# A change to a kernel

A Trainium2 kernel in raw Bass. Each change is traced through the code before it is run; then its result is given, and at the end why.

## The inputs

From the reference program:

~~~python
D_MODEL = 1024
BATCH = 1
SEQ = 512
DEPTH = 2
GRID_W = 64
EPS = 1e-6
Q_BLOCK = 128
ROPE_THETA = 10000.0
NEG_INF = -1e30
N_GROUPS = 4
GROUP_WIDTH = D_MODEL // N_GROUPS
MIX_WIDTH = N_GROUPS * GROUP_WIDTH
D_FF = 256 * ((8 * D_MODEL // 3 + 255) // 256)
NA_HEAD_DIM = 64
NA_HEADS = GROUP_WIDTH // NA_HEAD_DIM
NA_KH = 8
NA_KW = 16
MLA_HEADS = 4
MLA_V = GROUP_WIDTH // MLA_HEADS
MLA_NOPE = 64
MLA_ROPE = 32
MLA_Q_RANK = D_MODEL // 4
MLA_KV_RANK = D_MODEL // 8
DIFF_HEADS = 4
DIFF_V = GROUP_WIDTH // DIFF_HEADS
DIFF_QK = DIFF_V // 2
GQA_HEADS = 4
GQA_KV_HEADS = 2
GQA_DIM = GROUP_WIDTH // GQA_HEADS
T5_BUCKETS = 32
T5_MAX_DIST = 128
A_IN = 3 * NA_HEADS * NA_HEAD_DIM
B_IN = MLA_Q_RANK + MLA_KV_RANK + MLA_ROPE
C_IN = 3 * DIFF_HEADS * DIFF_V
D_IN = (GQA_HEADS + 2 * GQA_KV_HEADS) * GQA_DIM
IN_WIDTH = A_IN + B_IN + C_IN + D_IN
IN_SPLITS = [A_IN, A_IN + B_IN, A_IN + B_IN + C_IN]
DEPTH_2 = 1
D_MIX = D_MODEL
D_GROUP = D_MIX // 4
HEAD_DIM = 64
def setup_inputs(seed=0):
    out = dict(first_inputs(seed))
    for name, value in second_inputs(seed + 1).items():
        if name != "x":
            out[name + "_2"] = value
    return out
def setup_inputs(seed=0):
    import zlib
    import numpy as np
    out = dict(_drawn_inputs(seed))
    spreads = {}
    factors = {'na_q_norm': 2.801,
     'na_k_norm': 3.006,
     'mla_q_lat_norm': 3.06,
     'mla_q_norm': 3.273,
     'mla_k_norm': 2.911,
     'diff_q_norm': 3.804,
     'diff_k_norm': 3.815,
     'gqa_q_norm': 3.039,
     'b_forget_2': 46.28,
     'rwkv_w2_2': 8.0,
     'rwkv_a0_2': 4.501,
     'rwkv_a2_2': 4.441,
     'rwkv_ln_g_2': 5.867,
     'rwkv_ln_b_2': 8.0,
     'lru_conv_b_2': 4.053,
     'lru_b_a_2': 64.0,
     'lru_b_x_2': 50.524}
    for name, (base, spread) in spreads.items():
        noise = np.random.default_rng([zlib.crc32(name.encode()), seed]).standard_normal(out[name].shape)
        drawn = base * np.exp(spread * noise) if base else spread * noise
        out[name] = jnp.asarray(drawn.astype(out[name].dtype))
    for name, factor in factors.items():
        out[name] = (out[name] * factor).astype(out[name].dtype)
    return out
~~~

## The kernel

This version passes the check below. Parts that the changes do not touch are left out, as marked.

~~~python
from contextlib import ExitStack
import numpy as np
import concourse.bass as bass
from concourse import mybir
F32 = mybir.dt.float32
F32R = mybir.dt.float32r
ALU = mybir.AluOpType
ACT = mybir.ActivationFunctionType
AX = mybir.AxisListType
P = 128
D = 1024
S = 512
# ... lines 13 to 18 left out
KD = D // P
KF = F // P
T = S // P
HEADS = 4
HD = G // HEADS
NA_KH, NA_KW = 8, 16
NOPE, ROPE = 64, 32
QKD = NOPE + ROPE
Q_RANK, KV_RANK = D // 4, D // 8
DQK = HD // 2
# ... lines 29 to 38 left out
PW = 256
# ... lines 40 to 42 left out
N_FFN = 2 * N_HALF
IN_BLOCKS = [[(NA_QK, 2 * PW)], [(GQ_QK, 2 * PW)], [(C_Q, B_IN)], [(DF_QK, 2 * PW)], [(NA_V, PW), (DF_V, PW)]]
IN_WIDTH = [sum(w for _, w in pieces) for pieces in IN_BLOCKS]
assert sum(IN_WIDTH) == IN_W and G == PW == Q_RANK and max(IN_WIDTH) == 2 * PW
N_IN = 2 * len(IN_BLOCKS)
N_PROJ = N_IN * T
N_COPY = len(IN_BLOCKS) * T
KB = KD // 2
PAN_IN = N_FFN
PAN_LAT = PAN_IN + N_IN
PAN_OUT = PAN_LAT + 1
PAN_FFN2 = PAN_OUT + D // PW
N_PAN = PAN_FFN2 + N_FFN
assert KH % 2 and KD % 2 == 0
# ... lines 57 to 64 left out
for _name, _n in (("mla_q_norm", QKD), ("mla_k_norm", QKD), ("gqa_q_norm", HD), ("gqa_k_norm", HD),
                  ("diff_lambda", 4 * DQK), ("lambda_init", 1), ("one_less_init", 1)):
    ROWS[_name] = sum(n for _, n in ROWS.values()), _n
N_ROWS = sum(n for _, n in ROWS.values())
SEGS = [(NA_QK, 0, 8, HD), (C_Q, 8, 1, Q_RANK), (C_Q + Q_RANK, 9, 1, KV_RANK), (DF_QK, 10, 16, DQK),
# ... lines 70 to 73 left out
def attention_pairs():
    tiles = range(T)
    na, mla = ([(m, i, (h, h + 1)) for h in (0, 2) for i in tiles] for m in ("na", "mla"))
    gqa = [("gqa", i, (h, h + 2)) for h in (0, 1) for i in tiles]
    diff = [("diff", i, (2 * h, 2 * h + 1)) for h in range(HEADS) for i in tiles]
    pairs = list(na)
    for n in range(2 * T):
        pairs += [diff[n], gqa[n]]
    rest, last = diff[2 * T:], list(mla)
# ... lines 83 to 86 left out
PAIRS = attention_pairs()
N_P = len(PAIRS)
DIFF = [p for p, x in enumerate(PAIRS) if x[0] == "diff"]
MIXERS = ["na", "gqa", "diff", "mla"]
MIX_AT = {"na": 0, "mla": 1, "diff": 2, "gqa": 3}
TILE_END = {m: [max(p for p, x in enumerate(PAIRS) if x[0:2] == (m, i)) for i in range(T)] for m in MIXERS}
FIRST = {m: min(p for p, x in enumerate(PAIRS) if x[0] == m) for m in MIXERS}
RING = 3
TURN_LAG, MIX_LAG = 2, 3
OUT_SPLIT = N_P - 3
GN_ROOT, GN_SCALE, GN_TURN = MIX_LAG + 1, MIX_LAG + 2, MIX_LAG + 4
GROUPS = {"na": SEGS[0:1], "gqa": SEGS[4:5], "lat": SEGS[1:3], "diff": SEGS[3:4]}
# ... lines 99 to 112 stand in the diff
N_TURNED = len(TURNS)
TURN_FREED = {"up": "up", "na": "turn", "lat": "turn", "diff": "turn", "gqa": "turn", "mla": "turn"}
N_TP = sum(TURN_FREED.get(k) == "turn" for k, _, _ in TURNS)
TURNS_BY_STEP = {}
for _n, (_, _, _at) in enumerate(TURNS):
# ... lines 118 to 124 stand in the diff
    return k if rest == 0 and 0 <= k < n else None
def turn_at(kind, j):
    return [x[0:2] for x in TURNS].index((kind, j))
def turns_freed(n):
    kinds = [TURN_FREED.get(k, "y") for k, _, _ in TURNS[0:n + 1]]
    return kinds[n], kinds.count(kinds[n])
def turn_bank(n):
    kind, j, _ = TURNS[n]
    return {"na": j % 2, "lat": j % 2, "diff": j % 2, "y diff": 1 - j, "y mla": 1 - j}.get(kind, 1)
# ... lines 134 to 157 left out
IN2_STEPS = [(n, kind, at, t) for n, (kind, at) in enumerate(IN2_KINDS)
             for t in range({"tok": T, "lora": 1}.get(kind, 2))]
# ... lines 160 to 164 left out
LORA_STEP = next(m for m, x in enumerate(IN2_STEPS) if x[1] == "lora")
def in2_step(kind, at, t=1):
    return next(m for m, x in enumerate(IN2_STEPS) if x[1:] == (kind, at, t))
# ... lines 168 to 199 left out
def at_layer(l, per_layer, n):
    return l * per_layer + n
# ... lines 202 to 207 left out
def build_program(nc, A, out):
    ctx = ExitStack()
    with ctx:
# ... lines 211 to 221 left out
        h_hi = sb("h_hi", [P, KD, S], F32R)
        h_lo_at = place[0]
        h_lo = sb("h_lo", [P, KD, S], F32R)
# ... lines 225 to 262 left out
        total = sb("total", [P, 8])
        share = sb("share", [P, 8])
        ratio = sb("ratio", [P, 1])
        lam = sb("lam", [P, 4])
        junk = sb("junk", [P, G])
        gain_rope = sb("gain_rope", [P, 2, T, 2 * ROPE])
        rope_ms = sb("rope_ms", [P, T])
# ... lines 270 to 277 stand in the diff
        mix_rows = mixed[:, :, :, :].rearrange("p a t n -> p (a t n)").rearrange("p (j s) -> p j s", j=4)
        silu, hid_full = probs, probsT
        x_gain = mix_rows[:, 0:2, :]
        sq_sum, rstd = mix_rows[:, 2, :], mix_rows[:, 3, :]
        sq_row, diag = probs, probsT[:, 0, :]
        sq_next, sq_next_row = rstd, probsT
# ... lines 284 to 292 left out
        assert KEY_ROPE + T * ROPE <= KF * S
# ... lines 294 to 298 left out
        banks = ctx.enter_context(nc.psum_tensor("bank", [P, 8 * S], F32))
        bank = [banks[:, b * S:(b + 1) * S] for b in range(8)]
# ... lines 301 to 310 left out
        def value_half(mixer, h):
            return {"na": h % 2, "diff": h // 2 % 2, "gqa": h // 2, "mla": 1}[mixer] * HD
        def pair_probs(p):
            if p % RING == 2:
                return late_hi if p < FIRST["diff"] else qk_T[:, KF - 2:KF]
# ... lines 316 to 318 left out
        def mix_of(mixer):
            if mixer == "gqa":
                return spare_hi[:, 2:4].rearrange("p a s -> p (a s)").rearrange("p (t n) -> p t n", t=T)
            return mixed[:, mixer == "diff"]
        def mix_gain(mixer, j):
            return col("diff_subln") if mixer == "diff" else col(mixer + "_beta", j)
# ... lines 325 to 365 left out
        y_split = sem("y_split")
        y_free = sem("y_free")
# ... lines 368 to 373 left out
        proj_copied = sem("proj_copied")
# ... lines 375 to 379 left out
        turned = sem("turned")
# ... lines 381 to 389 left out
        probs_ready = sem("probs_ready")
# ... lines 391 to 398 left out
        out_done = sem("out_done")
# ... lines 400 to 543 left out
        def parts(at, k, n, a=0):
            return [w[:, at, a:a + k * n].rearrange("p (k n) -> p k n", k=k) for w in (w_hi, w_lo)]
# ... lines 546 to 549 left out
        def slot(l, i):
            return at_layer(l, N_PAN, i) % 2
# ... lines 552 to 565 left out
        def _(sp):
# ... lines 567 to 572 left out
            def take(l, i, more=0):
                sp.wait_ge(split_ready[slot(l, i)], used(l, i, more) + 1)
# ... lines 575 to 580 left out
            def load_down(l, f, i, half, d, more=0):
                take(l, i, more)
                w = w_down[f][l].rearrange("(k p) n -> p k n", p=P)
                for a, b in ((0, KH // 2), (KH // 2, KH)):
                    sp.dma_start(raw[:, slot(l, i), a * P:b * P].rearrange("p (k n) -> p k n", k=b - a),
                                 w[:, half * KH + a:half * KH + b, bass.ds(d * P, P)]).then_inc(raw_loaded[slot(l, i)], 16)
            def load_columns(l, i, w, pieces, k0=0, kn=KD):
# ... lines 588 to 591 left out
                for a, m in pieces:
                    step = kn // 2 if len(pieces) == 1 else kn
                    for k in range(0, kn, step):
                        sp.dma_start(to[:, k:k + step, o:o + m], k_rows(w, l)[:, k0 + k:k0 + k + step, a:a + m])\
                            .then_inc(raw_loaded[slot(l, i)], 16)
# ... lines 597 to 615 left out
            for l in range(DEPTH):
# ... lines 617 to 621 left out
                sp.dma_start(uq, k_rows(A["mla_w_uq"], l)).then_inc(raw_loaded[slot(l, PAN_LAT)], 16)
                sp.dma_start(ukv, A["mla_w_ukv"][l]).then_inc(raw_loaded[slot(l, PAN_LAT)], 16)
# ... lines 624 to 665 left out
        def _(pe):
# ... lines 667 to 684 left out
            def spread_roots(n, both):
                pe.wait_ge(diag_ready, n + 1)
                for b, d in ((MISC + 1, diag), (MISC, diag_in)) if both else ((MISC + 1, diag),):
                    for t in range(T):
                        cut = slice(t * P, (t + 1) * P)
# ... lines 690 to 705 left out
            def split(l, i, more=0):
                pe.wait_ge(split_ready[slot(l, i)], used(l, i, more) + 2)
            def gate_up(l, i, b, g, more=0, ready=None, between=None):
                split(l, i, more)
                pe.wait_ge(pair_free, g + 1)
                for j in range(2):
                    last = product(bank[2 * b + j][:, :], w_parts(slot(l, i), KD, P, slice(None), j * D), h_parts(), KD,
                                   ready if j == 0 else None)
                    if j == 0 and between is not None:
                        between()
                last.then_inc(gate_up_done, 1)
            def first_gate_up():
# ... lines 718 to 720 left out
                product(bank[0][:, :], w_parts(0, KD, P, slice(None)), h_parts(), KD, 0)
                split(0, 0)
                pe.wait_ge(x_copied_dve, 1)
                product(bank[1][:, :], w_parts(0, KD, P, slice(None), D), h_parts(), KD).then_inc(gate_up_done, 1)
# ... lines 725 to 727 left out
            def down(l, i, b, d, hid_count, more=0):
                split(l, i, more)
                pe.wait_ge(down_added, d + 1)
                product(bank[MIXED + b][:, :], w_parts(slot(l, i), KH, P, slice(None)),
                        [lambda k, x=x: x[:, k, :] for x in (hid_hi, hid_lo)], KH, hid=hid_count).then_inc(down_done, 1)
            def ffn(l, f):
                c = 0 if f == 1 else 2
                for half in range(2):
                    first, g = ffn_first(f, half), hid_at(l, f, half)
                    if half == 0:
# ... lines 738 to 742 left out
                        spread_roots(q, next_ is not None)
# ... lines 744 to 753 left out
            def project(l):
                for n in range(N_IN):
                    i, w, (block, part) = PAN_IN + n, IN_WIDTH[n // 2], divmod(n, 2)
                    for t in range(T):
                        if n == NA_TURN_PANEL + t // 2:
                            turn(l, t)
                        if n == LAT_TURN_PANEL + t // 2:
# ... lines 761 to 766 stand in the diff
                        product(bank[t][:, 0:w], h_parts(slice(t * P, (t + 1) * P), part * KB),
                                w_parts(slot(l, i), KB, w, slice(None)), KB,
                                operand(l, 1) + part * KB if block == 0 and t == 0 else None,
                                begin=(part == 0), end=(part == 1)).then_inc(proj_done, 1)
                        if m == 2:
                            sums_of_squares(norm_at(l, MIX_NORM))
            def turn(l, n):
                kind, t, _ = TURNS[n]
                behind = turn_behind(n)
                if behind is not None:
                    freed, count = turns_freed(behind)
                    pe.wait_ge({"turn": turn_copied, "up": up_copied, "y": y_split}[freed],
                               at_layer(l, {"turn": N_TP, "up": 2 * T, "y": 2 * len(MIXERS)}[freed], count))
                if kind in ("y diff", "y mla") and turn_bank(n) == 0:
                    pe.wait_ge(mix_taken, at_layer(l, N_P, N_P))
                b = bank[MISC + turn_bank(n)]
                if kind == "up":
                    latents_up(l, b, *divmod(t, 2)).then_inc(turned, 1)
                    return
                if kind in GROUPS:
                    order = list(GROUPS).index(kind)
                    pe.wait_ge(prepared, at_layer(l, (len(GROUPS) + 2) * T, order * T + t + 1))
                    a, m = GROUPS[kind][0][0], {"lat": 3, "gqa": 3}.get(kind, 4)
                    parts = [proj[:, t, a + j * P:a + (j + 1) * P] for j in range(m)]
                elif kind == "mla":
                    pe.wait_ge(prepared, at_layer(l, (len(GROUPS) + 2) * T, len(GROUPS) * T + t + 1))
                    a = (MQ_AT, MK_AT)[t % 2]
                    parts = [proj[:, t // 2, a + h * QKD:a + (h + 1) * QKD] for h in range(HEADS)]
                else:
                    mixer = MIXERS.index(kind[2:])
                    pe.wait_ge(gn_scaled, at_layer(l, len(MIXERS), mixer + 1))
                    parts = [mix_of(kind[2:])[:, i, t * P:(t + 1) * P] for i in range(T)]
                for j, part in enumerate(parts):
                    last = pe.transpose(b[0:part.shape[1], j * P:(j + 1) * P], part, ident[:, :])
                last.then_inc(turned, 1)
            def latents_up(l, b, t, j):
                if t == 0 and j == 0:
                    pe.wait_ge(raw_loaded[slot(l, PAN_LAT)], (used(l, PAN_LAT) + 1) * 32)
                    pe.wait_ge(turn_copied, at_layer(l, N_TP, turns_freed(turn_at("diff", T - 1))[1]))
# ... lines 806 to 808 left out
                for k in range(2):
                    last = pe.matmul(b[:, 0:HEADS * QKD], lat_T[k][:, t * P:(t + 1) * P], uq[:, k, :],
                                     start=(k == 0), stop=(k == 1))
                return last
            def operands(l, mixer, h, i):
                cut = slice(i * P, (i + 1) * P)
# ... lines 815 to 823 stand in the diff
            def values(mixer, h, t):
                a = {"na": NA_V + h // 2 * P, "diff": DF_V + h // 4 * P, "gqa": GQ_V, "mla": KV_AT + h * P}[mixer]
                return proj[:, t, a + value_half(mixer, h):a + value_half(mixer, h) + HD]
            def weigh(to, share, value, begin, end):
                for half in range(2):
# ... lines 829 to 837 stand in the diff
                            pe.wait_ge(probs_ready, at_layer(l, 2 * N_P, 2 * (p - 1)))
                        if p == FIRST[mixer]:
                            last = turn_at(mixer, 2 * T - 1 if mixer == "mla" else T - 1)
                            pe.wait_ge(turn_copied, at_layer(l, N_TP, turns_freed(last)[1]))
                        for j, h in enumerate(heads):
                            q, k = operands(l, mixer, h, i)
                            pe.matmul(bank[SCORE + 2 * (p % 2) + j], q, k, start=True, stop=True).then_inc(scores_done, 1)
                    p = step - TURN_LAG
                    if 0 <= p < N_P:
                        single = PAIRS[p][0] == "diff"
                        if single:
                            pe.wait_ge(pair_ready, at_layer(l, len(DIFF), DIFF.index(p) + 1))
                        else:
                            pe.wait_ge(probs_ready, at_layer(l, 2 * N_P, 2 * (p + 1)))
                        if p:
                            pe.wait_ge(probsT_ready, at_layer(l, N_P, p))
# ... lines 854 to 859 left out
                    if 0 <= p < N_P:
                        pe.wait_ge(probsT_ready, at_layer(l, N_P, p + 1))
                        if p:
                            pe.wait_ge(mix_taken, at_layer(l, N_P, p))
                        else:
                            pe.wait_ge(turn_copied, at_layer(l, N_TP, turns_freed(turn_at("diff", T - 1))[1]))
                        mixer, i, heads = PAIRS[p]
                        for j in (1,) if mixer == "diff" else (0, 1):
                            for t in range(T):
                                o = j * P + value_half(mixer, heads[j])
                                last = weigh(bank[PAIR_MIXED][:, o:o + HD], pair_probsT(p)[:, j, t * P:(t + 1) * P],
                                             values(mixer, heads[j], t), t == 0, t == T - 1)
# ... lines 872 to 905 stand in the diff
                    if d % 2 == 0:
                        split(l, PAN_OUT + d // 2)
                    pe.wait_ge(out_added, at_layer(l, KD, d - 3))
                    products(d, range(KD), True, True)
            def out2_product(d, ks, terms, begin=False, end=False):
                i = slot(DEPTH, PAN2_OUT + d * P // PW)
                hi, lo = parts(i, KD, PW)
                cut = slice(d % 2 * P, (d % 2 + 1) * P)
                for k in ks:
                    for w, h in [((hi, h_hi), (hi, h_lo), (lo, h_hi))[n] for n in terms]:
                        last = pe.matmul(out2_bank(d), w[:, k, cut], h[:, k, :], start=begin and k == ks[0] and h is h_hi and w is hi,
                                         stop=end and k == ks[-1] and w is lo)
                return last
            for l in range(DEPTH):
# ... lines 920 to 926 stand in the diff
                    if t == 0:
                        split(DEPTH, n)
                    if m == PE_BESIDE["gates"][0]:
                        pe.wait_ge(small_loaded, 16 * 10)
                    if m >= 4:
                        if m - 4 in IN2_TOK:
                            pe.wait_ge(in2_tok, IN2_TOK.index(m - 4) + 1)
                        else:
                            pe.wait_ge(in2_feat, IN2_FEAT.index(m - 4) + 1)
                    ready = OPERAND_2 if m == 0 else None
                    if kind == "tok":
                        last = product(bank[m % 4][:, 0:G], h_parts(slice(t * P, (t + 1) * P)),
                                       w_parts(slot(DEPTH, n), KD, G, slice(None)), KD, ready)
                    else:
                        last = product(bank[m % 4][:, :], w_parts(slot(DEPTH, n), KD, P if kind == "lora" else G,
                                                                  slice(t * P, (t + 1) * P)), h_parts(), KD, ready)
# ... lines 943 to 948 left out
            def turn_tokens(n, parts, b):
                for j, part in enumerate(parts):
                    last = pe.transpose(bank[b][:, j * P:(j + 1) * P], part, ident[:, :])
                last.then_inc(turn2, 1)
            def lru_gate_products(ct):
# ... lines 954 to 957 left out
                for g, name in enumerate(("w_a", "w_x")):
                    for par in range(2):
                        rows_ = slice(par * HD, (par + 1) * HD)
# ... lines 961 to 963 left out
            def rwkv_rates(ct):
# ... lines 965 to 969 left out
                cut = slice(ct * P, (ct + 1) * P)
                for g in range(2):
                    rows_ = slice(g * RW_LORA, (g + 1) * RW_LORA)
                    last = pe.matmul(bank[MISC + g][:, :], small("lora_w")[rows_, cut], rw_lora[rows_, :],
# ... lines 974 to 1009 left out
            def fox():
                pe.wait_ge(in2_tok, len(IN2_TOK))
                pe.wait_ge(in2_feat, len(IN2_FEAT))
                for step in range(N_FOX + 3):
                    u = step
                    if u < N_FOX:
                        pair, i = FOX_UNITS[u]
                        n, cut = (i + 1) * P, slice(i * P, (i + 1) * P)
# ... lines 1018 to 1050 left out
            def stick():
                for step in range(N_STICK + 2):
# ... lines 1053 to 1093 left out
                    if step in (1, 2):
                        j = step - 1
                        pe.wait_ge(gated, 1)
                        if j:
                            pe.wait_ge(y_split, at_layer(DEPTH, 2 * len(MIXERS), 1))
# ... lines 1099 to 1101 left out
            def rwkv_turn(m):
                t, second = divmod(m, 2)
                cut = slice(t * P, (t + 1) * P)
# ... lines 1105 to 1110 left out
            def rwkv_pairs(e, right, b):
                for ci in range(2):
                    for pair in range(2):
                        for half in range(2):
                            t0 = (2 * e + ci) * P + half * HD
                            cut, rows_ = slice(t0, t0 + HD), slice(half * HD, (half + 1) * HD)
# ... lines 1117 to 1251 left out
            early, late = [0, 1, 2, 3, 6, 7], [4, 5]
            pe.wait_ge(lru_done, 2)
            pe.wait_ge(y_split, at_layer(DEPTH, 2 * len(MIXERS), 4))
            pe.wait_ge(hi_ready[slot(DEPTH, PAN2_OUT)], used(DEPTH, PAN2_OUT) + 1)
# ... lines 1256 to 1263 left out
            pe.wait_ge(y_split, at_layer(DEPTH, 2 * len(MIXERS), 6))
# ... lines 1265 to 1274 left out
            def turn_out(half):
                pe.wait_ge(y_scaled, (half + 1) * KD // 2)
                for t in range(T):
# ... lines 1278 to 1280 left out
                    if half and b in OUT_BANKS[0]:
                        pe.wait_ge(y_copied[0], OUT_BANKS[0].index(b) + 1)
# ... lines 1283 to 1289 left out
        def _(act):
            def split(l, i, n, more=0):
                at = slot(l, i)
                act.wait_ge(raw_loaded[at], (used(l, i, more) + 1) * 32)
                act.copy(w_hi[:, at, 0:n], raw[:, at, 0:n]).then_inc(hi_ready[at], 1)
# ... lines 1295 to 1303 left out
            def first_part(first, k, x):
                act.wait_ge(gain_ready, first + k + 1)
                act.copy(h_hi[:, k, :], x).then_inc(h_hi_ready, 1)
# ... lines 1307 to 1313 left out
            def norm_root(n, next_=None):
                act.preload_act_table_set("natural_log_exp_and_others")
                act.wait_ge(mean_ready, n + 1)
                inverse_root((rstd_tok if next_ is None else rstd_x)[:, :], mean_sq[:, :]).then_inc(rstd_ready, 1)
# ... lines 1318 to 1323 left out
            def hid_part(g, b, at):
                act.wait_ge(hid_whole, g + 1)
                act.copy(hid_hi_flat[:, at], hid_full[:, b, :]).then_inc(hid_hi_ready, 1)
# ... lines 1327 to 1332 left out
            def ffn(l, f):
                for half in range(2):
# ... lines 1335 to 1338 left out
                    def tile(j, i, next_):
                        at = bass.ds(i * (2 * S) + j * S, S) if i is not None else slice(j * S, (j + 1) * S)
                        turn_ = 0 if i is None else i * 2
                        more = 0 if i is None else i
# ... lines 1343 to 1375 left out
            def project(l):
                norm_root(norm_at(l, MIX_NORM))
                act.drain()
                for n in range(N_IN):
                    block, part = divmod(n, 2)
                    for t in range(T):
                        if n == NA_TURN_PANEL + t // 2:
                            turn_copy(l, t)
                        if n == LAT_TURN_PANEL + t // 2:
                            turn_copy(l, T + t)
                    for g in GROUPS:
# ... lines 1387 to 1392 stand in the diff
                            last = act.activation(proj[:, t, a:a + w], bank[t][:, o:o + w], ACT.Copy, scale=rstd_tok[:, t:t + 1])
                            o += w
                        last.then_inc(proj_copied, 1)
                    if n + 2 < N_IN:
                        act.wait_ge(proj_done, at_layer(l, N_PROJ, (n + 1) * T))
                        split(l, PAN_IN + n + 2, KB * IN_WIDTH[(n + 2) // 2])
                    for g in GROUPS:
                        if n == GROUP_PANEL[g]:
                            squares(l, g)
            def out_splits(l, first, done, count, after, finish):
                for c in range(2, D // PW + (2 if after is None else 1)):
                    if c < D // PW or after is not None:
                        act.wait_ge(done, count + (c - 1) * (PW // P))
                        split(l, first + c if c < D // PW else after + c - D // PW, PAN)
                    for j in range(PW // P):
                        finish((c - 2) * (PW // P) + j)
            def ffn2_operand(l):
                for k in range(KD):
                    if k < KD - 1:
                        act.wait_ge(y_free, at_layer(l, KD - 1, k + 1))
                    else:
                        act.wait_ge(out_done, at_layer(l, KD, KD))
# ... lines 1415 to 1419 left out
            def squares(l, g):
                order = list(GROUPS).index(g)
# ... lines 1422 to 1427 left out
            def seg_roots(l, g):
                order = list(GROUPS).index(g)
                act.wait_ge(seg_mean, at_layer(l, len(GROUPS), order + 1))
                inverse_root(group_of(seg_rs, g), group_of(seg_ms, g)).then_inc(seg_root, 1)
            def turn_copy(l, n):
                kind, t, _ = TURNS[n]
                act.wait_ge(turned, at_layer(l, N_TURNED, n + 1))
                whole = bank[MISC + turn_bank(n)]
                if kind == "up":
                    t, j = divmod(t, 2)
                    a, w = ((MQ_AT, HEADS * QKD), (KV_AT, HEADS * P))[j]
                    act.copy(proj[:, t, a:a + w], whole[:, 0:w])
                    if t >= 2:
                        act.wait_ge(lat_summed, at_layer(l, T, t - 1))
                    x, to = whole[:, 0:w], lat_squares(t, j)
                    if j:
                        x = x.rearrange("p (h n) -> p h n", h=HEADS)[:, :, 0:NOPE]
                        to = to.rearrange("p (h n) -> p h n", h=HEADS)
                    act.activation(to, x, ACT.Square).then_inc(up_copied, 1)
                    return
                b = whole[:, :].rearrange("p (j s) -> p j s", j=4)
                cut = slice(t * P, (t + 1) * P)
                if kind == "lat":
                    for j in range(2):
# ... lines 1452 to 1464 stand in the diff
            def attention(l):
                act.wait_ge(lam_dots, at_layer(l, 1, 1))
                act.activation(lam[:, 0:2], lam[:, 0:2], ACT.Exp).then_inc(lam_exps, 1)
                for step in range(N_STEPS + 3):
                    for n in TURNS_BY_STEP.get(step - 1, []):
                        if TURNS[n][0] in TURN_FREED:
                            turn_copy(l, n)
# ... lines 1472 to 1474 left out
                    if 0 <= p < N_P:
                        act.wait_ge(probs_turned, at_layer(l, N_P, p + 1))
                        if p >= 2:
                            act.wait_ge(mix_done, at_layer(l, N_P, p - 1))
                        if PAIRS[p][0] == "diff":
                            last = act.copy(pair_probsT(p)[:, 1, :], bank[PAIR_TURNED + 1])
                        else:
                            last = act.copy(pair_probsT(p), two_banks(PAIR_TURNED))
                        last.then_inc(probsT_ready, 1)
                    p = step
                    if p < N_P:
                        turned_score = -1.0 if PAIRS[p][0] in ("na", "diff") else 1.0
                        for j in range(2):
                            act.wait_ge(max_ready, at_layer(l, 2 * N_P, 2 * p + j + 1))
                            act.activation(pair_probs(p)[:, j, :], bank[SCORE + 2 * (p % 2) + j], ACT.Exp,
                                           bias=top[:, p % 2, j:j + 1], scale=turned_score,
                                           accum_out=total[:, 2 * (p % 4) + j:2 * (p % 4) + j + 1]).then_inc(probs_ready, 1)
                    if step == UP + 2 * T:
                        act.nop().then_inc(hi_ready[slot(l, PAN_LAT)], 1)
                    if step == ML_ROOT:
                        act.wait_ge(lat_mean, at_layer(l, 1, 1))
                        inverse_root(lat_rs[:, :, :], lat_ms[:, :, :]).then_inc(lat_root, 1)
                    for n, mixer in enumerate(MIXERS):
                        if step == TILE_END[mixer][-1] + GN_ROOT:
                            act.wait_ge(gn_mean, at_layer(l, len(MIXERS), n + 1))
                            heads = slice(0, HEADS if mixer == "diff" else 1)
                            inverse_root(mix_rs[:, n % 2, :, heads], mix_ms[:, n % 2, :, heads]).then_inc(gn_root, 1)
                    if step == OUT_SPLIT:
                        split(l, PAN_OUT, PAN)
                    if step == N_STEPS:
                        act.wait_ge(scores_done, at_layer(l, 2 * N_P, 2 * N_P))
                        split(l, PAN_OUT + 1, PAN)
            def y_first_part(l, n):
                mixer, j = TURNS[n][0][2:], TURNS[n][1]
                act.wait_ge(turned, at_layer(l, N_TURNED, n + 1))
                act.activation(h_hi[:, 2 * MIX_AT[mixer] + j, :], bank[MISC + turn_bank(n)], ACT.Copy,
# ... lines 1511 to 1514 left out
            def first_hi(k):
                act.wait_ge(x_turned, k + 1)
                act.activation(h_hi[:, k, :], bank[k][:, :], ACT.Copy, scale=first_gain[:, k:k + 1]).then_inc(h_hi_ready, 1)
            def first_copy(k):
                act.wait_ge(h_ready, k + 1)
                act.copy(xT[:, k, :], bank[k][:, :]).then_inc(x_copied_act, 1)
# ... lines 1521 to 1525 left out
            act.copy(w_hi[:, 0, 0:D], raw[:, 0, 0:D]).then_inc(first_gate_hi, 1)
# ... lines 1527 to 1531 left out
            act.copy(w_hi[:, 0, D:PAN], raw[:, 0, D:PAN]).then_inc(hi_ready[0], 1)
# ... lines 1533 to 1554 left out
            def project2():
                norm_root(norm_at(DEPTH - 1, NEXT_NORM), DEPTH - 1)
                act.wait_ge(diag_ready, spread_at(DEPTH - 1, NEXT_NORM) + 1)
                for m, (n, kind, at, t) in enumerate(IN2_STEPS):
# ... lines 1559 to 1567 left out
                    if kind == "feat" and at == SG_T and t == 1:
                        act.wait_ge(in2_feat, IN2_FEAT.index(m) + 1)
# ... lines 1570 to 1601 left out
            def lru_first_parts():
                for ct in range(2):
                    act.wait_ge(lru_done, ct + 1)
                    act.copy(h_hi[:, 6 + ct, :], lru_y[:, ct, :]).then_inc(lru_hi, 1)
# ... lines 1606 to 1638 left out
            def fox():
                for step in range(N_FOX + 3):
                    u = step - 2
                    if 0 <= u < N_FOX:
# ... lines 1643 to 1646 left out
                        act.copy(fox_pT[u % 2][:, :, 0:n], two_banks(4)[:, :, 0:n]).then_inc(fox_T, 1)
# ... lines 1648 to 1659 left out
                    if 0 <= m < 2 * T:
# ... lines 1661 to 1664 left out
                        act.copy(y[:, t, :], bank[7][:, G:2 * G]).then_inc(turn2_copied, 1)
            def stick():
                for step in range(N_STICK + 2):
# ... lines 1668 to 1684 left out
                    if step in (1, 2):
                        act.wait_ge(turn2, TURN2_FOX + step)
                        act.copy(h_hi[:, step - 1, :], bank[7][:, :]).then_inc(y_hi_ready, 1)
            def stick_first_parts():
                for pair in range(2):
                    act.wait_ge(sb_taken, pair + 1)
                    act.copy(h_hi[:, 2 + pair, :], sb_gated[:, pair, :]).then_inc(y_hi_ready, 1)
            def out_first_parts():
                for j in range(2):
                    act.wait_ge(turn2, TURN2_OUT + j + 1)
                    act.copy(h_hi[:, 4 + j, :], bank[MISC + j][:, :]).then_inc(y_hi_ready, 1)
# ... lines 1696 to 1708 left out
            def rwkv():
                for e in range(2):
                    act.wait_ge(fromv_done, e + 1)
                    act.copy(from_v[:, e, :], bank[MISC + e][:, :]).then_inc(fromv_ready, 1)
                for v in range(1, LEVELS):
                    for e in range(2):
                        act.wait_ge(level_u[e], v + 1)
                        act.copy(level_U[:, e, :], bank[LEVEL_U[e]][:, :]).then_inc(level_u_ready[e], 1)
# ... lines 1717 to 1744 left out
        def _(dve):
# ... lines 1746 to 1753 left out
            def split(l, i, n, more=0):
                at = slot(l, i)
                dve.wait_ge(hi_ready[at], used(l, i, more) + 1)
                dve.tensor_tensor(w_lo[:, at, 0:n], raw[:, at, 0:n], w_hi[:, at, 0:n].bitcast(F32), ALU.subtract)\
                    .then_inc(split_ready[at], 1)
# ... lines 1759 to 1761 left out
            def second_part(first, k, x):
                dve.wait_ge(h_hi_ready, first + k + 1)
                dve.tensor_tensor(h_lo[:, k, :], x, h_hi[:, k, :].bitcast(F32), ALU.subtract).then_inc(h_ready, 1)
# ... lines 1765 to 2005 left out
            def mla_key_rope(l):
                dve.wait_ge(proj_copied, at_layer(l, N_COPY, N_COPY))
# ... lines 2008 to 2045 left out
            def prepare(l, step):
# ... lines 2047 to 2054 left out
                if step == UP + 2 * T + 1:
                    dve.wait_ge(hi_ready[slot(l, PAN_LAT)], used(l, PAN_LAT) + 1)
                    dve.nop().then_inc(split_ready[slot(l, PAN_LAT)], 1)
# ... lines 2058 to 2065 left out
            def subtract_maps(l, p):
                a = 2 * (p % 4)
                dve.wait_ge(probs_ready, at_layer(l, 2 * N_P, 2 * (p + 1)))
# ... lines 2069 to 2076 left out
            def maxima(l, p):
                mixer, i, heads = PAIRS[p]
                if mixer in ("gqa", "mla"):
                    dve.wait_ge(scores_done, at_layer(l, 2 * N_P, 2 * (p + 1)))
# ... lines 2081 to 2083 left out
                for j, h in enumerate(heads):
                    dve.wait_ge(scores_done, at_layer(l, 2 * N_P, 2 * p + j + 1))
# ... lines 2086 to 2088 left out
            def take_mixed(l, p):
# ... lines 2090 to 2093 left out
                if mixer == "diff":
                    h, half = heads[0] // 2, value_half(mixer, heads[0])
                    dve.wait_ge(mix_done, at_layer(l, N_P, p + 1))
# ... lines 2097 to 2101 left out
                dve.wait_ge(mix_done, at_layer(l, N_P, p + 1))
# ... lines 2103 to 2110 left out
            def mix_sums(n, mixer, i):
# ... lines 2112 to 2119 left out
                if i == T - 1:
                    dve.drain()
                    parts = HEADS if mixer == "diff" else 1
                    mean_square(ms[:, :, 0:parts], G // parts).then_inc(gn_mean, 1)
# ... lines 2124 to 2129 left out
            def y_second_part(l, n):
                mixer, j = TURNS[n][0][2:], TURNS[n][1]
                k = 2 * MIX_AT[mixer] + j
                dve.wait_ge(y_hi_ready, at_layer(l, 2 * len(MIXERS), 2 * MIXERS.index(mixer) + j + 1))
                dve.scalar_tensor_tensor(h_lo[:, k, :], bank[MISC + turn_bank(n)], mix_gain(mixer, j),
                                         h_hi[:, k, :].bitcast(F32), ALU.mult, ALU.subtract).then_inc(y_split, 1)
            def attention(l):
                dve.wait_ge(bias_ready, at_layer(l, 1, 1))
                for step in range(N_STEPS + 3):
# ... lines 2139 to 2158 left out
                    for n, mixer in enumerate(MIXERS):
# ... lines 2160 to 2166 left out
                        if i == 0:
                            dve.wait_ge(gn_root, at_layer(l, len(MIXERS), n + 1))
# ... lines 2169 to 2176 left out
            def mix_out(l):
                def add(d):
                    dve.wait_ge(out_done, at_layer(l, KD, d + 1))
                    dve.tensor_tensor(xT[:, d, :], xT[:, d, :], bank[d % 4][:, :], ALU.add).then_inc(out_added, 1)
                    dve.drain()
                    gained(operand(l, 2), d, x_gains[:, d, :], col("ffn2_norm", d))
                def part(k):
                    second_part(operand(l, 2), k, x_gains[:, k, :])
                n = norm_at(l, FFN2_NORM)
                for d in range(KD - 1):
                    add(d)
                    if d in (1, 3):
                        split(l, PAN_OUT + 2 + d // 2, PAN)
                        add_square(n, d - 1)
                        add_square(n, d)
                    if d == 5:
                        split(l, PAN_FFN2, PAN)
                    if d in (4, 5):
                        add_square(n, d)
                for k in range(KD - 2):
                    part(k)
                add(KD - 1)
                part(KD - 2)
                add_square(n, KD - 2)
                part(KD - 1)
                add_square(n, KD - 1)
                split(l, PAN_FFN2 + 1, PAN)
                dve.drain()
                dve.nop().then_inc(x_ready, 1)
# ... lines 2206 to 2281 left out
            def turned_part(j, k, b):
                n = {0: 0, 4: 4}[k] + j
                dve.wait_ge(y_hi_ready, at_layer(DEPTH, 2 * len(MIXERS), n + 1))
                dve.tensor_tensor(h_lo[:, k + j, :], bank[b][:, :], h_hi[:, k + j, :].bitcast(F32), ALU.subtract)\
                    .then_inc(y_split, 1)
            def stick_second_part(pair):
                dve.wait_ge(y_hi_ready, at_layer(DEPTH, 2 * len(MIXERS), 2 + pair + 1))
                dve.tensor_tensor(h_lo[:, 2 + pair, :], sb_gated[:, pair, :], h_hi[:, 2 + pair, :].bitcast(F32), ALU.subtract)\
                    .then_inc(y_split, 1)
# ... lines 2291 to 2601 left out
def small_tables():
# ... lines 2603 to 2607 left out
    parts = {"levels": np.concatenate(levels, 1), "strict_T": s < t, "incl_T": s <= t, "eye": s == t,
# ... lines 2609 to 2684 left out
~~~

## The check

Each version is built for the chip and then run in the instruction-level simulator with its race detector on. The run must end, and the outputs must be finite and agree with the reference within bounds. A version can fail by a data race, a semaphore race, a deadlock, NaN or inf, wrong values, a read of memory that it has not written, or a refusal by the build. The simulator fills memory that was never written with NaN and refuses most reads of bytes that still belong to an earlier tile.

## Change 1, to the kernel above

~~~diff
--- before.py
+++ after.py
@@ -99,14 +99,16 @@
 GROUP_PANEL = {"na": 1, "gqa": 3, "lat": 5, "diff": 7}
 NA_TURN_PANEL = GROUP_PANEL["na"] + 4
 LAT_TURN_PANEL = GROUP_PANEL["lat"] + 3
+DIFF_TURN_PANEL = GROUP_PANEL["diff"] + 2
+assert DIFF_TURN_PANEL == N_IN - 1
 GQ_TURN = 2
 UP = GQ_TURN + T
 ML_SUM = UP + 2
 ML_ROOT = ML_SUM + 2 * T
-ML_SCALE = ML_ROOT
+ML_SCALE = ML_ROOT + 1
 ML_TURN = ML_SCALE + 1
 TURNS = ([("na", t, None) for t in range(T)] + [("lat", t, None) for t in range(T)] +
-         [("diff", t, t // 2) for t in range(T)] + [("gqa", t, GQ_TURN + t) for t in range(T)] +
+         [("diff", t, None) for t in range(T)] + [("gqa", t, GQ_TURN + t) for t in range(T)] +
          [("up", m, UP + m) for m in range(2 * T)] + [("mla", m, ML_TURN + m) for m in range(2 * T)] +
          [("y " + m, j, TILE_END[m][-1] + GN_TURN + j) for m in MIXERS for j in range(2)])
 TURNS.sort(key=lambda x: -1 if x[2] is None else x[2])
@@ -118,7 +120,7 @@
     TURNS_BY_STEP.setdefault(_at, []).append(_n)
 N_STEPS = TILE_END["mla"][-1] + GN_TURN
 assert GQ_TURN + T <= FIRST["gqa"] and ML_TURN + 2 * T <= FIRST["mla"] and FIRST["diff"] > 2
-assert all(len(x) == (2 if TURNS[x[0]][0] == "diff" else 1) for at, x in TURNS_BY_STEP.items() if at is not None)
+assert all(len(x) == 1 for at, x in TURNS_BY_STEP.items() if at is not None)
 assert TILE_END["na"][-1] + GN_TURN + 1 < FIRST["mla"] + MIX_LAG
 def nth(step, first, every, n):
     k, rest = divmod(step - first, every)
@@ -270,8 +272,12 @@
         proj = wide[:, 0:T * IN_W].rearrange("p (t n) -> p t n", t=T)
         x_tok = wide[:, 0:T * D].rearrange("p (t n) -> p t n", t=T)
         qk_T = work[:, :].rearrange("p (j s) -> p j s", j=KF)
-        DF_T, GQ_T, MQ_T, LAT_T, NA_T = 0, 4, 16, 16, 18
+        MQ_T, LAT_T, NA_T = 16, 16, 18
         assert LAT_T * S >= 4 * PAN and NA_T + 4 == KF
+        def df_tile(l):
+            return 4 * (slot(l, PAN_IN + N_IN - 1) == 0)
+        def gq_tile(l):
+            return 4 - df_tile(l)
         def mk_tile(l):
             return 8 + 4 * (slot(l, PAN_OUT) == 0)
         lat_T = [qk_T[:, LAT_T, :], qk_T[:, LAT_T + 1, :], wide[:, T * IN_W:T * IN_W + S]]
@@ -761,6 +767,9 @@
                             turn(l, T + t)
                     split(l, i)
                     for t in range(T):
+                        if n == DIFF_TURN_PANEL and t in (1, 3):
+                            turn(l, 2 * T + t - 1)
+                            turn(l, 2 * T + t)
                         m = n * T + t
                         if part == 0 and block:
                             pe.wait_ge(proj_copied, at_layer(l, N_COPY, (block - 1) * T + t + 1))
@@ -815,9 +824,9 @@
                 if mixer == "na":
                     q, k, b, n = NA_T + h // 2, NA_T + 2 + h // 2, h % 2 * HD, HD
                 elif mixer == "diff":
-                    q, k, b, n = DF_T + h // 4, DF_T + 2 + h // 4, h % 4 * DQK, DQK
+                    q, k, b, n = df_tile(l) + h // 4, df_tile(l) + 2 + h // 4, h % 4 * DQK, DQK
                 elif mixer == "gqa":
-                    q, k, b, n = GQ_T + h % 2, GQ_T + 2, h // 2 * HD, HD
+                    q, k, b, n = gq_tile(l) + h % 2, gq_tile(l) + 2, h // 2 * HD, HD
                 else:
                     q, k, b, n = MQ_T + h, mk_tile(l) + h, 0, QKD
                 return qk_T[b:b + n, q, cut], qk_T[b:b + n, k, :]
@@ -829,9 +838,33 @@
                     last = pe.matmul(to[half * HD:(half + 1) * HD], share[:, half * HD:(half + 1) * HD], value, start=begin, stop=end)
                 return last
             def attention(l):
-                pe.wait_ge(proj_copied, at_layer(l, N_COPY, N_COPY))
+                early = [2 * MIX_AT[m] + j for m in MIXERS[:-1] for j in range(2)]
+                late = [2 * MIX_AT[MIXERS[-1]] + j for j in range(2)]
+                def products(d, ks, begin, end):
+                    hi, lo = parts(slot(l, PAN_OUT + d * P // PW), KD, PW)
+                    cut = slice(d * P % PW, d * P % PW + P)
+                    for k in ks:
+                        if d < 4:
+                            y = MIXERS.index(next(m for m in MIXERS if MIX_AT[m] == k // 2))
+                            pe.wait_ge(y_split, at_layer(l, 2 * len(MIXERS), 2 * y + k % 2 + 1))
+                        for w, h in ((hi, h_hi), (hi, h_lo), (lo, h_hi)):
+                            last = pe.matmul(bank[d % 4], w[:, k, cut], h[:, k, :], start=(begin and k == ks[0] and w is hi and h is h_hi),
+                                             stop=(end and k == ks[-1] and w is lo))
+                        if d == KD - 1 and k < KD - 1:
+                            last.then_inc(y_free, 1)
+                    if end:
+                        last.then_inc(out_done, 1)
                 for step in range(N_STEPS):
                     p = step
+                    if p < 2:
+                        pe.wait_ge(proj_copied, at_layer(l, N_COPY, N_COPY - 2 * (1 - p)))
+                    if p == N_P + 1:
+                        pe.wait_ge(probs_ready, at_layer(l, 2 * N_P, 2 * (N_P - 1)))
+                        split(l, PAN_OUT)
+                        products(0, early[0:4], True, False)
+                    if p == N_P + 2:
+                        pe.wait_ge(probs_ready, at_layer(l, 2 * N_P, 2 * N_P))
+                        products(1, early[0:4], True, False)
                     if p < N_P:
                         mixer, i, heads = PAIRS[p]
                         if p >= 2:
@@ -872,34 +905,16 @@
                         last.then_inc(mix_done, 1)
                     for n in TURNS_BY_STEP.get(step, []):
                         turn(l, n)
-            def mix_out(l):
-                early = [2 * MIX_AT[m] + j for m in MIXERS[:-1] for j in range(2)]
-                late = [2 * MIX_AT[MIXERS[-1]] + j for j in range(2)]
-                def products(d, ks, begin, end):
-                    hi, lo = parts(slot(l, PAN_OUT + d * P // PW), KD, PW)
-                    cut = slice(d * P % PW, d * P % PW + P)
-                    for k in ks:
-                        if d < 4:
-                            y = MIXERS.index(next(m for m in MIXERS if MIX_AT[m] == k // 2))
-                            pe.wait_ge(y_split, at_layer(l, 2 * len(MIXERS), 2 * y + k % 2 + 1))
-                        for w, h in ((hi, h_hi), (hi, h_lo), (lo, h_hi)):
-                            last = pe.matmul(bank[d % 4], w[:, k, cut], h[:, k, :], start=(begin and k == ks[0] and w is hi and h is h_hi),
-                                             stop=(end and k == ks[-1] and w is lo))
-                        if d == KD - 1 and k < KD - 1:
-                            last.then_inc(y_free, 1)
-                    if end:
-                        last.then_inc(out_done, 1)
-                pe.wait_ge(probs_ready, at_layer(l, 2 * N_P, 2 * N_P))
-                split(l, PAN_OUT)
                 for d in range(2):
-                    products(d, early, True, False)
+                    products(d, early[4:], False, False)
+                split(l, PAN_OUT + 1)
+                products(2, early, True, False)
                 for n in TURNS_BY_STEP[N_STEPS] + TURNS_BY_STEP[N_STEPS + 1]:
                     turn(l, n)
-                split(l, PAN_OUT + 1)
-                products(2, early, True, False)
+                products(3, early[0:3], True, False)
                 for d in range(2):
                     products(d, late, False, True)
-                products(3, early, True, False)
+                products(3, early[3:], False, False)
                 for d in range(2, 4):
                     products(d, late, False, True)
                 for d in range(4, KD):
@@ -920,7 +935,6 @@
                 ffn(l, 1)
                 project(l)
                 attention(l)
-                mix_out(l)
                 ffn(l, 2)
             def project2():
                 for m, (n, kind, at, t) in enumerate(IN2_STEPS):
@@ -1387,6 +1401,9 @@
                         if n == GROUP_PANEL[g] + 1:
                             seg_roots(l, g)
                     for t in range(T) if part else ():
+                        if n == DIFF_TURN_PANEL and t in (1, 3):
+                            turn_copy(l, 2 * T + t - 1)
+                            turn_copy(l, 2 * T + t)
                         act.wait_ge(proj_done, at_layer(l, N_PROJ, n * T + t + 1))
                         o = 0
                         for a, w in IN_BLOCKS[block]:
@@ -1452,13 +1469,13 @@
                         act.activation(lat_T[j][:, cut], b[:, j, :], ACT.Copy, scale=col("mla_q_lat_norm", j))
                     last = act.activation(lat_T[2][:, cut], b[:, 2, :], ACT.Copy, scale=col("mla_kv_lat_norm"))
                 elif kind == "gqa":
-                    last = act.copy(qk_T[:, GQ_T:GQ_T + 3, cut], b[:, 0:3, :])
+                    last = act.copy(qk_T[:, gq_tile(l):gq_tile(l) + 3, cut], b[:, 0:3, :])
                 elif kind == "mla":
                     o = mk_tile(l) if t % 2 else MQ_T
                     last = act.activation(qk_T[0:QKD, o:o + HEADS, t // 2 * P:(t // 2 + 1) * P], b[0:QKD], ACT.Copy,
                                           scale=col(("mla_q_col", "mla_k_col")[t % 2])[0:QKD])
                 else:
-                    o = NA_T if kind == "na" else DF_T
+                    o = NA_T if kind == "na" else df_tile(l)
                     act.activation(qk_T[:, o:o + 2, cut], b[:, 0:2, :], ACT.Copy, scale=col(kind + "_q_norm"))
                     last = act.activation(qk_T[:, o + 2:o + 4, cut], b[:, 2:4, :], ACT.Copy, scale=col(kind + "_k_norm"))
                 last.then_inc(turn_copied, 1)
~~~

### Trace

1. The diff, hunk by hunk.
 - Constants: `DIFF_TURN_PANEL` = 7 + 2 = 9 = `N_IN - 1`. `ML_SCALE` moves up one step, and the diff turns get key `None`.
 - Assertion: one turn per step, without the diff exception.
 - Tiles: `DF_T`, `GQ_T` become `df_tile(l)`, `gq_tile(l)`, chosen by slot parity.
 - PE `project`: diff turns inside panel 9, at t = 1 and 3 (banks MISC, MISC+1, `turned`).
 - PE `operands`: the new tile names.
 - PE `attention`: the `proj_copied` wait is divided between steps 0 and 1; output products start at steps N_P+1 and N_P+2 (banks 0, 1).
 - PE tail: `mix_out` is absorbed; the wait for PAN_OUT+1 and `products(2, ...)` move ahead of the last y turns.
 - The `mix_out(l)` call goes.
 - ACT `project`: four diff `turn_copy` calls in panel 9. ACT `turn_copy`: the new tile names.

2. Turn numbering. Does the diff index still match the semaphores? The stable sort with key -1 keeps na 0-3, lat 4-7, diff 8-11. At t=1, `2 * T + t - 1` gives 8 and then 9; at t=3, 10 and 11. ACT's `turn_copy` awaits `turned` n+1 = 9, 10, 11, 12, in that sequence. Previously diff had keys 0 and 1, hence the same indices. `turns_freed(11)` still counts 12 copies. The numbering matches.

3. Step table. T=4: UP=6, ML_SUM=12-2+(-2)=8, ML_ROOT=16, ML_SCALE=17, ML_TURN=18, so the up turns are at 6-13 and mla at 18-25. GN_TURN is 7. na occupies pairs 0-7 (y na at 14, 15), and diff/gqa alternate over 8-23 (y gqa at 30, 31). No two turns share a printed step there. The assertion `ML_TURN + 2 * T <= FIRST["mla"]` now needs 26. The order of pairs 24-39 is left out, so FIRST["mla"] is not certain; the old assertion needed 25. ML_SUM's line reads UP + 2 = 8, which agrees.

4. Correction to the arithmetic form in step 3: ML_SUM is simply 6 + 2 = 8; the other numbers stand. A strict alternation diff, mla from 24 would end diff at 38 and put y diff at 45, 46, colliding with y mla at 46, which the old assertion already forbade. An order with two diffs first (24, 25, then alternating) gives FIRST mla = 26, y diff 44, 45. That fits; the hidden lines are consistent with a pass but do not show one.

5. Tile placement. Does ACT overwrite live weights? `mk_tile` and the assertion `LAT_T * S >= 4 * PAN` indicate that tiles 0-3 and 4-7 are two slots of one weight array; the declaration is left out. `df_tile` is the slot opposite panel 9, which is panel 8's. PE issues all panel 8 products before panel 9's turns. Per the Trainium skill's tensor engine page, matmuls start and complete in program order, so `turned` at a diff transpose follows the last read of panel 8. ACT's `n + 2 < N_IN` makes no split after panel 9, which it makes at n=7. DVE's subtraction over panel 8 preceded the `split_ready` that PE awaited. The write is ordered.

6. gqa takes panel 9's slot. Its first copy needs `turned` 13, issued at step 2, after every panel 9 product. PAN_OUT = PAN_IN + 11 has panel 9's parity, so ACT's `split(l, PAN_OUT, PAN)` at step 37 covers gqa's tile, whose last score is pair 23. diff lies in PAN_OUT+1's slot, rewritten only after `scores_done` 2*N_P. Both layers follow, since the tile depends on parity.

7. Panel 9 as a cycle. PE: lat turns 6, 7; product t=0; turns 8, 9; products t=1, 2; turns 10, 11; product t=3. ACT: lat copies; copy t=0; turn copies 8, 9; copies t=1, 2; turn copies 10, 11; copy t=3. Turns 10 and 11 need the banks of 8 and 9, which ACT frees at its t=1. With part 1, PE has no `proj_copied` wait. PE and ACT do not block each other.

8. DVE's share: the turn awaits `prepared` 3*T + t + 1 = 13 at t=0. Could DVE hold that behind all of `proj_copied`? `mla_key_rope` awaits N_COPY = 20, and ACT reaches only 17 before turn copy 8. If DVE prepared diff after that wait, everything would stop. ACT's `seg_roots` for diff runs at n=8 and needs no later panel. The DVE order stands in left-out lines; the author's panel 7 + 2 suits preparation inside the projection. This remains the first exposed dependency, without a printed contradiction.

9. Divided wait: at step 0 PE needs 18, so panel 9's banks 0 and 1 have been copied. Scores of pair 0 write those banks. Step 1 needs 20 before banks 2 and 3. Values are first read at step 3. Every removed protection is covered.

10. Early products at step 41. Bank 0 last held pair 38's scores. `probs_ready` 78 means ACT's exponentials through pair 38 are done, and each waited on `max_ready`, so DVE's read is past too. Step 42 needs 80 before bank 1. `early[0:4]` = [0, 1, 6, 7] awaits y counts 1-4, from turns at 14, 15, 30, 31. No scores follow pair 39. Thus the shared banks are clean.

11. `split(l, PAN_OUT)` at step 41 needs DVE's part. ACT makes its half at step 37. DVE's attention body is left out; a split near that step would need mixes only up to about pair 35, which PE has issued.

12. Accumulation: bank 0 starts with k=0, continues with [4, 5], then late [2, 3] with stop. Bank 3 starts with early[0:3], then early[3:], then late. Only one `start` occurs per bank group; the PSUM page makes a start clear its own bank alone, and turns use MISC banks. All eight k are included exactly once.

13. Tail: PE now awaits PAN_OUT+1 before y mla turns. ACT makes that split at step N_STEPS; its loop to N_STEPS+2 fits y copies one step after their turns, hence after the split. That y loop (1472-1474) and DVE's split place are left out. PE meanwhile requires y_split 5 and 6, from turns inside the loop. No cycle appears in print.

14. Forecast. Two possible hangs, in DVE's preparation order and its PAN_OUT+1 split, rest on unseen lines; the mla assertion likewise. The riskiest new access is ACT's write to `df_tile` during panel 9, closed by `act.wait_ge(turned, ...)` after the in-order panel 8 products. A pass is the likeliest result.

Verdict before the run: it passes the check (chance of passing: 72 in 100).

### Result

The version passed the check. It also gave the right result on a Trainium2 chip.

## Why change 1 passed

A near version failed with a data race:

~~~text
RaceCondition: Single-core race (core 0)
WRITE(work_56) without proper synchronization with prior op READ(w_hi_57) which is PE instruction #6955, but this WRITE is only synchronized with PE instructions through #6948.
Prior Instruction I-5091 :  PE Matmult out=[dt.float32@bank_set+512:[[4096, 128], [1, 512]]] in=[dt.float32r@w_hi_57_set:[[4096, 128], [1, 512]], dt.float32r@h_lo_51_set+2176:[[4096, 128], [1, 128]]] start_tensor_calc=False stop_tensor_calc=False tile_size=(128, 128) tile_position=(0, 0) 
[cut]
~~~

From that version to this one:

~~~diff
--- before.py
+++ after.py
@@ -273,6 +273,10 @@
         x_tok = wide[:, 0:T * D].rearrange("p (t n) -> p t n", t=T)
         qk_T = work[:, :].rearrange("p (j s) -> p j s", j=KF)
-        DF_T, GQ_T, MQ_T, LAT_T, NA_T = 0, 4, 16, 16, 18
+        MQ_T, LAT_T, NA_T = 16, 16, 18
         assert LAT_T * S >= 4 * PAN and NA_T + 4 == KF
+        def df_tile(l):
+            return 4 * (slot(l, PAN_IN + N_IN - 1) == 0)
+        def gq_tile(l):
+            return 4 - df_tile(l)
         def mk_tile(l):
             return 8 + 4 * (slot(l, PAN_OUT) == 0)
@@ -821,7 +825,7 @@
                     q, k, b, n = NA_T + h // 2, NA_T + 2 + h // 2, h % 2 * HD, HD
                 elif mixer == "diff":
-                    q, k, b, n = DF_T + h // 4, DF_T + 2 + h // 4, h % 4 * DQK, DQK
+                    q, k, b, n = df_tile(l) + h // 4, df_tile(l) + 2 + h // 4, h % 4 * DQK, DQK
                 elif mixer == "gqa":
-                    q, k, b, n = GQ_T + h % 2, GQ_T + 2, h // 2 * HD, HD
+                    q, k, b, n = gq_tile(l) + h % 2, gq_tile(l) + 2, h // 2 * HD, HD
                 else:
                     q, k, b, n = MQ_T + h, mk_tile(l) + h, 0, QKD
@@ -1466,5 +1470,5 @@
                     last = act.activation(lat_T[2][:, cut], b[:, 2, :], ACT.Copy, scale=col("mla_kv_lat_norm"))
                 elif kind == "gqa":
-                    last = act.copy(qk_T[:, GQ_T:GQ_T + 3, cut], b[:, 0:3, :])
+                    last = act.copy(qk_T[:, gq_tile(l):gq_tile(l) + 3, cut], b[:, 0:3, :])
                 elif kind == "mla":
                     o = mk_tile(l) if t % 2 else MQ_T
@@ -1472,5 +1476,5 @@
                                           scale=col(("mla_q_col", "mla_k_col")[t % 2])[0:QKD])
                 else:
-                    o = NA_T if kind == "na" else DF_T
+                    o = NA_T if kind == "na" else df_tile(l)
                     act.activation(qk_T[:, o:o + 2, cut], b[:, 0:2, :], ACT.Copy, scale=col(kind + "_q_norm"))
                     last = act.activation(qk_T[:, o + 2:o + 4, cut], b[:, 2:4, :], ACT.Copy, scale=col(kind + "_k_norm"))
~~~

The riskiest spot is panel 9. Between its products, ACT now copies the turned diff heads into tiles that share memory with `w_hi`.

In `df_tile`, `4 * (slot(l, PAN_IN + N_IN - 1) == 0)` picks the slot opposite panel 9, which is panel 8's. ACT's wait on `turned` comes after transposes issued behind every panel 8 product, and the Trainium skill's tensor engine page says matmuls complete in program order. `gq_tile` takes panel 9's slot only from step 2 on, when those products precede the awaited turn.

The near version kept `DF_T` at 0. `N_PAN` is odd and `N_FFN` even, so panel 9 uses slot 1 in layer 0 but slot 0 in layer 1, under tiles 0-3. The message agrees. The PE read starts at column 0 of `w_hi_57` and writes `bank_set+512`. Its `h_lo` offset, 2176 = 4 * 512 + 128, means k = 4 and t = 1: the second-half product issued right after the first two diff turns. The `work_56` write was ordered only through PE #6948, before read #6955. The writing instruction is cut off; it is likely the diff `turn_copy` in layer 1. The deciding rule, that an engine's overwrite must be synchronized with another engine's last read of those bytes, comes from the message. The near version on a chip is not run.

The trace in hindsight. The forecast was right. Step 5 decided it: it placed diff in panel 8's slot and ordered ACT's copy behind panel 8's products through `turned`; step 6 did the same for gqa in panel 9's slot. The overlap of `work` with the weights was inferred there, since the declaration is left out; the message, naming `work_56` against `w_hi_57`, supports it. Doubts resting on left-out lines were DVE's preparation order (step 8), the `PAN_OUT` splits (steps 11 and 13), where step 11's "about pair 35" was a guess, and the mla assertion (steps 3 and 4). The pass shows that the build accepts the schedule and that none of these hangs.

To carry over. When a copy is moved earlier, into a phase that still reads double-buffered weights sharing its memory, work out the slot of the panel in use for every layer; with an odd number of panels per layer, a fixed destination that is free in one layer is live in the next.
